# A change to a kernel

A Trainium2 kernel in raw Bass. Each change is traced through the code before it is run; then its result is given, and at the end why.

## The inputs

From the reference program:

~~~python
D_MODEL = 1024
BATCH = 1
SEQ = 1024
DEPTH = 1
D_CONV = D_MODEL // 2
D_ATTN = D_MODEL - D_CONV
D_MIX = D_CONV + D_ATTN
HEAD_DIM = 64
N_HEADS = D_ATTN // HEAD_DIM
CONV_GROUPS = D_CONV // HEAD_DIM
CONV_WIDTH = 3
ROPE_DIM = HEAD_DIM // 4
ROPE_THETA = 500000.0
N_IDX_HEADS = 8
IDX_DIM = 64
TOPK_MAX = 256
Q_BLOCK = 128
EPS = 1e-6
kernel_name = "hybrid_conv_dsa_parallel_heads"
SPLIT_SIZES = [D_CONV, D_CONV, D_CONV, D_CONV,
               D_ATTN, D_ATTN, D_ATTN, D_ATTN,
               N_IDX_HEADS * IDX_DIM, IDX_DIM, N_IDX_HEADS]
D_IN = sum(SPLIT_SIZES)
_drawn_inputs = setup_inputs
def setup_inputs(seed: int = 0) -> dict:
    key = jax.random.key(seed)
    ks = jax.random.split(key, 14)
    f32 = jnp.float32
    x = jax.random.normal(ks[0], (BATCH, SEQ, D_MODEL), f32)
    c = jax.random.normal(ks[1], (BATCH, D_MODEL), f32)
    offsets = jax.random.randint(ks[2], (BATCH, 1), 0, 1024, dtype=jnp.int32)
    positions = (jnp.arange(SEQ, dtype=jnp.int32)[None, :] + offsets).astype(jnp.int32)
    w_ada = jax.random.normal(ks[3], (D_MODEL, 3 * D_MODEL), f32) * (0.5 * D_MODEL ** -0.5)
    b_ada = jax.random.normal(ks[4], (3 * D_MODEL,), f32) * 0.1
    norm_in = 1.0 + 0.05 * jax.random.normal(ks[5], (D_MODEL,), f32)
    w_in = jax.random.normal(ks[6], (D_MODEL, D_IN), f32) * (D_MODEL ** -0.5)
    conv_w = jax.random.normal(ks[7], (CONV_WIDTH, D_CONV), f32) * (CONV_WIDTH ** -0.5)
    conv_b = jax.random.normal(ks[8], (D_CONV,), f32) * 0.02
    gn_conv = 1.0 + 0.05 * jax.random.normal(ks[9], (D_CONV,), f32)
    gn_attn = 1.0 + 0.05 * jax.random.normal(ks[10], (D_ATTN,), f32)
    w_out = jax.random.normal(ks[11], (D_MIX, D_MODEL), f32) * (D_MIX ** -0.5)
    norm_f = 1.0 + 0.05 * jax.random.normal(ks[12], (D_MODEL,), f32)
    return {"x": x, "c": c, "positions": positions, "w_ada": w_ada, "b_ada": b_ada,
            "norm_in": norm_in, "w_in": w_in, "conv_w": conv_w, "conv_b": conv_b,
            "gn_conv": gn_conv, "gn_attn": gn_attn, "w_out": w_out, "norm_f": norm_f}
def setup_inputs(seed=0):
    import zlib
    import numpy as np
    out = dict(_drawn_inputs(seed))
    spreads = {}
    factors = {'conv_b': 8.0, 'gn_conv': 7.071, 'gn_attn': 7.071}
    for name, (base, spread) in spreads.items():
        noise = np.random.default_rng([zlib.crc32(name.encode()), seed]).standard_normal(out[name].shape)
        drawn = base * np.exp(spread * noise) if base else spread * noise
        out[name] = __import__('jax').numpy.asarray(drawn.astype(out[name].dtype))
    for name, factor in factors.items():
        out[name] = (out[name] * factor).astype(out[name].dtype)
    return out
~~~

## The kernel

This version passes the check below. Parts that the changes do not touch are left out, as marked.

~~~python
from contextlib import ExitStack
import numpy as np
import concourse.bass as bass
from concourse import mybir
P = 128
D = 1024
S = 1024
KT = D // P
NB = S // P
HD = 64
NH = 8
NIH = 8
NT = 4
# ... lines 14 to 16 left out
HALF = 512
EPS = 1e-6
# ... lines 19 to 32 left out
V_CW, V_CB, V_GC, V_GA = 32, 44, 48, 52
V_FREQ, V_SIGN, V_EPS, V_COLS = 56, 57, 58, 64
def two_pi_parts():
    left, parts = 2 * np.pi, []
    for _ in range(3):
# ... lines 38 to 41 left out
UNITS = ([("ik", 0)] + [("aq", t) for t in range(NT)] + [("iq", t) for t in range(NT)]
         + [("ak", t) for t in range(NT)] + [("av", t) for t in range(NT)]
         + [(s, t) for t in range(NT) for s in ("cc", "cu", "cb", "cz")] + [("az", t) for t in range(NT)])
NU = len(UNITS)
# ... lines 46 to 49 left out
    after = {
        ("aq", 0): [("iwt", 0)],
        ("aq", 3): [("gate", 0)],
        ("ak", 2): [("idx", 2), ("idx", 3)],
        ("ak", 3): [("idx", 4), ("idx", 5), ("idx", 6), ("idx", 7)],
        ("av", 2): [("vt", 0)],
# ... lines 56 to 70 left out
SCORES_IN = {UNIT[("ak", 3)]: (2, 8), UNIT[("av", 0)]: (4, 0), UNIT[("av", 1)]: (6, 0)}
HL_POOL = (2, 5)
IDX_BLOCKS = range(TOPK // P, NB)
NI = len(IDX_BLOCKS)
# ... lines 75 to 85 stand in the diff
    with ExitStack() as ctx:
        base = 16512
        used = [0]
        def at(name, shape, dt, kb):
            off = base + int(kb * 1024)
            assert off % 32 == 0
            return nc.alloc_sbuf_tensor_at(name, shape, dt, offset=off)
        def sem(name):
            return ctx.enter_context(nc.semaphore(name))
        arena = ctx.enter_context(nc.sbuf_tensor("arena", [P, 207 * 256], F32))
        hH = at("hH", [P, KT, S], F32R, 0)
        hL = at("hL", [P, KT, S], F32R, 32)
# ... lines 98 to 101 left out
        bias = at("bias", [P, 36 * P], BF16, 92)
        score = at("score", [P, 33 * P], F32, 93.5)
        identF = at("identF", [P, P], F32, 110)
        pairs = at("pairs", [P, P], F32, 110.5)
        vec = at("vec", [P, V_COLS], F32, 111.5)
# ... lines 107 to 145 left out
        VV = at("VV", [P, NB, NH, 2 * HD], F32R, 113)
# ... lines 147 to 154 left out
        azs = at("azs", [P, NT, S], F32, 170)
        yconv = at("yconv", [P, NT, S], F32, 189)
        qs = [at(f"qs{i}", [P, S], F32R, kb) for i, kb in enumerate((145, 157))]
        ks1 = [at(f"ks1_{i}", [P, S], F32R, kb) for i, kb in enumerate((149, 161))]
        ks2 = [at(f"ks2_{i}", [P, S], F32R, kb) for i, kb in enumerate((153, 165))]
# ... lines 160 to 172 stand in the diff
        gw = at("gw", [P, 4, D], F32, 113)
        gacc = at("gacc", [P, D], F32, 129)
        bgate = at("bgate", [1, D], F32, 133)
        grow = at("grow", [1, D], F32, 137)
        gate = at("gate", [P, D], F32, 106)
        yH = [at(f"yH{i}", [P, KT, P], F32R, kb) for i, kb in enumerate((145, 153, 161, 113))]
        yL = [at(f"yL{i}", [P, KT, P], F32R, kb) for i, kb in enumerate((149, 157, 165, 117))]
# ... lines 180 to 182 left out
        te = at("te", [P, 2, D], F32, 137)
        ps = ctx.enter_context(nc.psum_tensor("ps", [P, 8, HALF], F32))
        def two(b):
            return ps[:, b:b + 2, :].rearrange("p b n -> p (b n)")
        dx = nc.dram_tensor("rope_x", [3, NH, ROPE, S], F32).ap()
# ... lines 188 to 193 stand in the diff
        s_wa = [sem(f"s_wa{i}") for i in range(4)]
        s_ones = sem("s_ones"); s_csilu = sem("s_csilu"); s_sumsq = sem("s_sumsq")
# ... lines 196 to 202 left out
        s_unit = sem("s_unit"); s_evac = sem("s_evac")
# ... lines 204 to 214 left out
        s_cvp = sem("s_cvp"); s_cvd = sem("s_cvd"); s_cvr = sem("s_cvr"); s_cvn = sem("s_cvn")
        s_pad = sem("s_pad")
        s_wo = sem("s_wo"); s_woH = sem("s_woH"); s_woL = sem("s_woL"); s_woLd = sem("s_woLd")
        s_stack = [sem(f"s_stack{i}") for i in range(2)]
# ... lines 219 to 228 stand in the diff
        s_yH = sem("s_yH"); s_yL = sem("s_yL"); s_op = sem("s_op"); s_og = sem("s_og")
        s_xe = [sem("s_xe0"), sem("s_xe1")]
# ... lines 231 to 244 left out
        def chunks(sb):
            return [(j, max(0, j - 4 * sb)) for j in range(4 * sb + 4)]
        CH = [(h, sb, j, c) for h in range(NH) for sb in range(2) for j, c in chunks(sb)]
# ... lines 248 to 269 stand in the diff
            engine.tensor_tensor(hlL[m % 2][:], T[sec][:, t, :], hlH[m % 2][:].bitcast(F32),
                                 ALU.subtract).then_inc(s_splL, 1)
        def low_h(engine, waits, kt, done):
            waits.wait_ge(s_h, kt + 1)
            waits.wait_ge(s_hH, kt + 1)
            engine.tensor_tensor(hL[:, kt, :], xT[:, kt, :], hH[:, kt, :].bitcast(F32), ALU.subtract).then_inc(done, 1)
        block = ctx.enter_context(nc.Block())
        @block.sync
        def _(sp):
# ... lines 279 to 342 left out
            for kind, n in SCHEDULE:
# ... lines 344 to 373 left out
                if UNITS[n] in (("iq", 2), ("ak", 2), ("cu", 0)):
# ... lines 375 to 383 stand in the diff
                if h >= 2:
                    sp.wait_ge(s_lg, NB * (h - 1))
                t, r = h // 2, rows(h)
                for i, dst in enumerate((qs, ks1, ks2)):
                    for half in range(2):
# ... lines 389 to 405 stand in the diff
                if b + 2 < NB:
# ... lines 407 to 411 left out
        def _(pe):
# ... lines 413 to 428 left out
            def unit(n):
# ... lines 430 to 438 left out
                for half in range(2):
                    out = ps[0:m, 2 * (n % 2) + half, :]
                    cols = slice(HALF * half, HALF * half + HALF)
                    for kt in range(KT):
                        if n == 0 and half == 0:
                            pe.wait_ge(s_hH, kt + 1)
                            if kt in HL_POOL:
                                pe.wait_ge(s_hLp, HL_POOL.index(kt) + 1)
                            else:
                                pe.wait_ge(s_hL, kt + 1 - sum(k < kt for k in HL_POOL))
# ... lines 449 to 459 stand in the diff
                if u == 0:
# ... lines 461 to 473 left out
            for kind, n in SCHEDULE:
# ... lines 475 to 496 left out
                elif kind == "cn":
# ... lines 498 to 500 left out
                    else:
                        pe.wait_ge(s_cvd, n)
# ... lines 503 to 544 stand in the diff
                g = 2 * h + sb
                pe.wait_ge(s_pl, k + 1)
                if k == 0:
                    pe.wait_ge(s_vv, NT)
                if j == 0 and g >= 2:
                    pe.wait_ge(s_o, g - 1)
                out = ps[:, 6 + sb, P * c:HALF]
                pe.matmul(out, VV[:, j, h, :], phH[:, k % NPH, P * c:HALF], start=(j == 0), stop=False, skip_group_check=True)
# ... lines 553 to 615 stand in the diff
            for b in range(4, NB):
                out_part(b, 0)
                out_part(b, 1)
        @block.scalar
        def _(act):
            A = nc.scalar.activation
# ... lines 622 to 644 left out
            def evacuate(n):
# ... lines 646 to 681 left out
                elif sec == "az":
                    A(azs[:, t, :], src, ACT.Silu).then_inc(s_evac, 1)
            def taps(t):
                act.wait_ge(s_cvs, t + 1)
                A(conv0[:], convs[:, 2:2 + S], ACT.Identity, bias=vec[:, V_CB + t:V_CB + t + 1],
                  scale=vec[:, V_CW + 8 + t:V_CW + 9 + t]).then_inc(s_cvt, 1)
# ... lines 688 to 693 stand in the diff
            A(tabS[:], ang[:], ACT.Sin).then_inc(s_trig, 1)
            A(turns[:], ang[:], ACT.Abs).then_inc(own_act, 1)
            act.wait_ge(s_red, 2)
# ... lines 697 to 702 stand in the diff
                    sec, t = UNITS[n]
# ... lines 704 to 734 left out
                if (kind, n) in SPLITS:
                    sec = SPLITS[(kind, n)]
                    for t in range(NT):
                        m = NT * SECT[sec] + t
                        if t == 0:
                            act.wait_ge(s_back, 16 + 32 * (SECT[sec] + 1))
# ... lines 741 to 760 stand in the diff
                act.wait_ge(s_pv, last_chunk(g) + 1)
# ... lines 762 to 816 stand in the diff
                    high(b + 4, 1)
# ... lines 818 to 820 left out
                A(oe[:, b % 2, :], te[:, b % 2, :], ACT.Square, accum_out=fin[:, b:b + 1]).then_inc(s_fsq, 1)
# ... lines 822 to 824 left out
        def _(dve):
# ... lines 826 to 991 left out
            dve.wait_ge(s_vones, 3)
# ... lines 993 to 1006 stand in the diff
                r = rows(h)
                dve.wait_ge(s_tmp, g + 1)
                v.tensor_tensor(ya[r, h // 2, HALF * sb:HALF * sb + HALF], ps[r, 6 + sb, :], tmp[r, :], ALU.add).then_inc(s_o, 1)
            def square_den(t):
                dve.wait_ge(s_exp, 2 * NB * (t + 1))
                if t:
                    dve.wait_ge(s_dt, t)
                v.tensor_tensor(dsq[:], den[:, t, :, :], den[:, t, :, :], ALU.mult).then_inc(s_dsq, 1)
# ... lines 1015 to 1035 stand in the diff
            def low_y(b, part):
                dve.wait_ge(s_yH, Y_AT[(b, part)] + 1)
                k = slice(NT * part, NT * part + NT)
                v.tensor_tensor(yL[b % Y_SLOTS][:, k, :], (yconv, ya)[part][:, :, P * b:P * b + P],
# ... lines 1040 to 1078 stand in the diff
                dve.wait_ge(s_op, b + 1)
                if b >= 2:
                    dve.wait_ge(s_fin, b - 1)
                v.tensor_tensor(te[:, b % 2, :], two(2 * (b % 4)), gate[:], ALU.mult).then_inc(s_og, 1)
                dve.wait_ge(s_og, b + 1)
                dve.wait_ge(s_xe[b % 2], 16 * (b // 2 + 1))
                v.tensor_tensor(te[:, b % 2, :], te[:, b % 2, :], xe[:, b % 2, :], ALU.add).then_inc(s_res, 1)
                if b + 4 < NB:
                    low_y(b + 4, 0)
                    low_y(b + 4, 1)
                dve.wait_ge(s_fsq, b + 1)
                v.tensor_scalar(fin[:, b:b + 1], fin[:, b:b + 1], 1.0 / D, EPS, ALU.mult, ALU.add).then_inc(s_fv, 1)
# ... lines 1091 to 1096 left out
        def _(pool):
# ... lines 1098 to 1107 left out
            for kind, n in SCHEDULE:
# ... lines 1109 to 1154 left out
                if kind == "vt":
                    for e in range(2):
# ... lines 1157 to 1159 left out
                        mm = g.tensor_tensor(VV[:, :, 2 * n + e, o:o + HD], vfull[:, :, 2 * n + e, o:o + HD],
                                             VV[:, :, 2 * n + e, HD - o:2 * HD - o].bitcast(F32), ALU.subtract)
                    mm.then_inc(s_vv, 1)
# ... lines 1163 to 1197 stand in the diff
    def columns(v):
        return np.asarray(v).reshape(-1, P).T
    w_in = np.asarray(w_in)
# ... lines 1201 to 1204 left out
    for at, v in ((V_C, c), (V_NORM, norm_in), (V_BSH, b_ada[:D]), (V_BSC, b_ada[D:2 * D]), (V_CW, conv_w),
                  (V_CB, conv_b), (V_GC, gn_conv), (V_GA, gn_attn)):
# ... lines 1207 to 1212 left out
    arrays = {
        "x": x, "positions": positions, "w_ada": w_ada, "w_out": w_out, "norm_f": norm_f, "b_gate": b_ada[2 * D:],
        "w_ik": w_in[:, 4608:4680].reshape(KT, P, 72).transpose(1, 0, 2),
# ... lines 1216 to 1223 stand in the diff
    aps = {k: nc.dram_tensor("in_" + k, arrays["in_" + k].shape, mybir.dt.from_np(arrays["in_" + k].dtype),
                             kind="ExternalInput").ap() for k in INPUTS}
    aps["out"] = nc.dram_tensor("out", (1, S, D), F32, kind="ExternalOutput").ap()
    build(nc, aps)
    return run_bass_kernel_spmd(nc, [arrays], core_ids=[0]).results[0]["out"]
~~~

## The check

Each version is built for the chip and then run in the instruction-level simulator with its race detector on. The run must end, and the outputs must be finite and agree with the reference within bounds. A version can fail by a data race, a semaphore race, a deadlock, NaN or inf, wrong values, a read of memory that it has not written, or a refusal by the build. The simulator fills memory that was never written with NaN and refuses most reads of bytes that still belong to an earlier tile.

## Change 1, to the kernel above

~~~diff
--- before.py
+++ after.py
@@ -75,11 +75,37 @@
 HALVINGS = 10
 NPH = 3
 PV_LAG = 2
-EXP_LAG = 1
+STEPS = 12
+LOGITS_AT = (4, 11, 13, 16, 18, 21, 23, 26)
+MAX_AT = (6, 11, 14, 16, 17, 22, 23, 25)
+EXP_AT = (10, 14, 17, 17, 22, 24, 27, 30)
+FIRST_LOGITS, FIRST_MAX, FIRST_EXP = (-1, 0, 2, 5), (-1, 1, 3, 5), (0, 2, 4, 6)
+TMP_AT, OUT_AT = 4, 5
+LAST = 2 * STEPS * (NH - 1)
+DSQ_AT = {24 * (2 * t + 1) + (9 if t < NT - 1 else 7): t for t in range(NT)}
+DENS_AT = {24 * (2 * t + 1) + (11 if t < NT - 1 else 9): t for t in range(NT)}
+KEEP_AT = {24 * (2 * t + 1) + (13 if t < NT - 1 else 11): t for t in range(NT)}
+SUMS_AT = {24 * (2 * t + 2) + 11 + 4 * half: (t, half) for t in range(NT - 1) for half in range(2)}
+SUMS_AT[LAST + 17] = (NT - 1, 0)
+GATE_AT = {24 * (2 * t + 2) + 12: t for t in range(NT - 1)}
+ADD_AT = {24 * (2 * t + 2) + 13 + 4 * half: (t, half) for t in range(NT - 1) for half in range(2)}
+ADD_AT[LAST + 19] = (NT - 1, 0)
+OUT_HIGH_AT = {24 * (2 + ct) + 15: ct for ct in range(4)}
+EARLY_PARTS = {3: 2, 4: 2, 5: 2, 6: 2, 7: 2, 8: 2, 10: 2, 11: 2}
+def places(at, first):
+    out = {}
+    for i, x in enumerate(first):
+        out.setdefault(x, []).append(4 + i)
+    for h in range(1, NH):
+        for i, x in enumerate(at):
+            out.setdefault(2 * STEPS * (h - 1) + x, []).append(NB * h + i)
+    return out
+LOGITS = places(LOGITS_AT, FIRST_LOGITS)
+MAXES = places(MAX_AT, FIRST_MAX)
+EXPS = places(EXP_AT, FIRST_EXP)
 Y_SLOTS = 4
 Y_ORDER = [(b, 0) for b in range(4)] + [(b, 1) for b in range(4)] + [(b, part) for b in range(4, NB) for part in range(2)]
 Y_AT = {y: n for n, y in enumerate(Y_ORDER)}
-EARLY_OUT = {1: (0, 1), 2: (2, 3)}
 LATE_OUT = (4, 5, 6, 7)
 LATE_DVE = (5, 7)
 def build(nc, a):
@@ -160,13 +186,11 @@
         prob = [at("prob0", [P, 10 * P], F32, 101), at("prob1", [P, 26 * P], F32, 16)]
         phH = at("phH", [P, NPH, HALF], F32R, 80)
         phL = at("phL", [P, 2, HALF], F32R, 86)
-        dexp = at("dexp", [16, 4, P], F32, 90)
         tmp = at("tmp", [P, HALF], F32, 29)
         nmx = at("nmx", [P, NB * NH], F32, 111.75)
         den = at("den", [P, NT, 2, NB], F32, 112.75)
         dsq = at("dsq", [P, 2, NB], F32, 112)
-        sel = at("sel", [16, P], F32, 169)
-        delta = at("delta", [16, NB], F32, 188)
+        dden = at("dden", [P, S], F32, 106)
         dT = at("dT", [16, P], F32, 188.25)
         ya = at("ya", [P, NT, S], F32, 64)
         ysq = [at(f"ysq{i}", [P, HALF], F32, kb) for i, kb in enumerate((186, 205))]
@@ -188,6 +212,7 @@
         dp = nc.dram_tensor("rope_partner", [3, NH, ROPE, S], F32).ap()
         dr = nc.dram_tensor("rope_rotated", [3, NH, ROPE, S], F32).ap()
         dgate = nc.dram_tensor("gate_row", [D], F32).ap()
+        dd = nc.dram_tensor("den_rows", [NT, 16, P], F32).ap()
         dqk = nc.dram_tensor("qk_halves", [2, 2, NT, P, S], F32).ap()
         s_const = sem("s_const"); s_pos = sem("s_pos")
         s_x = [sem(f"s_x{t}") for t in range(NB)]
@@ -219,10 +244,10 @@
         s_vh = sem("s_vh"); s_vv = sem("s_vv")
         s_lg = sem("s_lg"); s_mx = sem("s_mx"); s_exp = sem("s_exp")
         s_tp = sem("s_tp"); s_ph = sem("s_ph"); s_pl = sem("s_pl"); s_pv = sem("s_pv")
-        s_tmp = sem("s_tmp"); s_o = sem("s_o"); s_delta = sem("s_delta")
-        s_dsq = sem("s_dsq"); s_dt = sem("s_dt"); s_dc = sem("s_dc"); s_dx = sem("s_dx")
+        s_tmp = sem("s_tmp"); s_o = sem("s_o")
+        s_dsq = sem("s_dsq"); s_dt = sem("s_dt"); s_dc = sem("s_dc"); s_dout = sem("s_dout"); s_din = sem("s_din")
         s_ysq = sem("s_ysq"); s_yss = sem("s_yss"); s_yln = sem("s_yln"); s_yrs = sem("s_yrs")
-        s_yn = sem("s_yn"); s_ya = sem("s_ya")
+        s_yg = sem("s_yg"); s_add = sem("s_add"); s_ya = sem("s_ya")
         s_gw = [sem(f"s_gw{i}") for i in range(4)]
         s_gacc = sem("s_gacc"); s_gp = sem("s_gp"); s_grow = sem("s_grow"); s_gout = sem("s_gout")
         s_gate = sem("s_gate"); s_nf = sem("s_nf"); s_bg = sem("s_bg")
@@ -248,22 +273,18 @@
         CH_AT = {u[:3]: n for n, u in enumerate(CH)}
         def last_chunk(g):
             return CH_AT[(g // 2, g % 2, 4 * (g % 2) + 3)]
-        DENS, SUMS = -1, -2
-        SLOTS = []
-        for h in range(NH):
-            for sb in range(2):
-                SLOTS += [(h, sb, j) for j, _ in chunks(sb)]
-                if h % 2 == 0 and h and sb == 0:
-                    SLOTS.append((h // 2 - 1, DENS, 0))
-                if h % 2 == 0 and h and sb == 1:
-                    SLOTS += [(h // 2 - 1, SUMS, half) for half in range(2)]
-        SLOTS += [(NT - 1, DENS, 0)] + [(NT - 1, SUMS, half) for half in range(2)]
-        SLOT_AT = {u: n for n, u in enumerate(SLOTS)}
+        TMPS = {2 * last_chunk(g) + 2 + TMP_AT: g for g in range(2 * NH - 1)}
+        OUTS = {2 * last_chunk(g) + 2 + OUT_AT: g for g in range(2 * NH - 1)}
         def prob_of(sb, b):
             o = sum(4 * sb + x + 1 for x in range(b)) * P
             return prob[sb][:, o:o + (4 * sb + b + 1) * P]
-        def slot_bank(u):
-            return 4 + SLOT_AT[u] % 2
+        def logit_bank(u):
+            n = (u % NB + 1) * P
+            return ps[:, 4 + u, 0:n] if u < 4 else two(2 * (u % 2))[:, 0:n]
+        def sums_bank(t, half):
+            if t < NT - 1:
+                return (1, 3)[half]
+            return (3, 7)[half]
         def section_low(engine, waits, sec, t):
             m = NT * SECT[sec] + t
             waits.wait_ge(s_splH, m + 1)
@@ -375,9 +396,17 @@
                     spill({"iq": "aq", "ak": "iq", "cu": "ak"}[sec])
             sp.wait_ge(s_cvn, NT)
             sp.wait_ge(s_mask, NI)
-            sp.dma_start(gate[:], dgate.rearrange("(o n) -> o n", o=1).broadcast_to([P, D])).then_inc(s_gate, 16)
             for i in range(2):
                 sp.wait_ge(s_spill[i], 16 * (4 * 2 + 4 * 4))
+            def spread_den(t):
+                sp.wait_ge(s_dc, t + 1)
+                sp.dma_start(dd[t], dT[:]).then_inc(s_dout, 16)
+                sp.wait_ge(s_dout, 16 * (t + 1))
+                if t:
+                    sp.wait_ge(s_add, 2 * t)
+                for e in range(2):
+                    sp.dma_start(dden[HD * e:HD * e + HD, :],
+                                 dd[t, NB * e:NB * e + NB, :].rearrange("(o b) n -> o (b n)", o=1).broadcast_to([HD, S])).then_inc(s_din, 16)
             for h in range(NH):
                 if h == 2:
                     sp.wait_ge(s_unit, NU)
@@ -389,17 +418,19 @@
                         part = half if i == 0 else i - 1
                         sp.dma_start(dst[h % 2][HD * half:HD * half + HD, :].bitcast(F32),
                                      dqk[min(i, 1), part, t, r, :]).then_inc(s_stack[h % 2], 16)
-                if h == 0:
-                    sp.dma_start(sel[:], a["sel"]).then_inc(s_delta, 16)
-                    sp.dma_start(delta[:], a["delta"]).then_inc(s_delta, 16)
                 if h == 2:
                     for ct in range(KT):
                         sp.dma_start(wo[:, ct, :], a["w_out"][P * ct:P * ct + P, :]).then_inc(s_wo, 16)
-            sp.wait_ge(s_tp, len(CH))
+                if h >= 3 and h % 2:
+                    spread_den((h - 3) // 2)
+            sp.wait_ge(s_tp, last_chunk(2 * NH - 2) + 1)
             sp.dma_start(normf[:], a["norm_f"].rearrange("(o n) -> o n", o=1).broadcast_to([P, D])).then_inc(s_nf, 16)
-            sp.wait_ge(s_pv, len(CH))
+            spread_den(NT - 1)
+            sp.wait_ge(s_pv, CH_AT[(NH - 1, 1, 3)] + 1)
             for b in range(2):
                 sp.dma_start(xe[:, b, :], a["x"][0, P * b:P * b + P, :]).then_inc(s_xe[b], 16)
+            sp.wait_ge(s_add, 2 * NT)
+            sp.dma_start(gate[:], dgate.rearrange("(o n) -> o n", o=1).broadcast_to([P, D])).then_inc(s_gate, 16)
             for b in range(NB):
                 sp.wait_ge(s_fin, b + 1)
                 sp.dma_start(a["out"][0, P * b:P * b + P, :], oe[:, b % 2, :]).then_inc(s_out[b % 2], 16)
@@ -449,11 +480,37 @@
                         pe.matmul(out, wH[:, n % 2, kt, 0:m], hH[:, kt, cols], start=(kt == 0), stop=False)
                         pe.matmul(out, wH[:, n % 2, kt, 0:m], hL[:, kt, cols], start=False, stop=False)
                         mm = pe.matmul(out, wL[:, n % 2, kt, 0:m], hH[:, kt, cols], start=False, stop=(kt == KT - 1))
+                        if n == NU - 1 and half == 1 and 2 <= kt < 6:
+                            logits(kt - 2)
                         at_step = KT * half + kt + 1
                         while b and at_step > first and scored * (2 * KT - first) < 2 * NIH * (at_step - first):
                             index_scores(b + scored // NIH, scored % NIH)
                             scored += 1
                 mm.then_inc(s_unit, 1)
+            def logits(u):
+                h, i = u // NB, u % NB
+                if i == 0:
+                    pe.wait_ge(s_stack[h % 2], 96 * (h // 2 + 1))
+                n = (i + 1) * P
+                if u == 0:
+                    pe.wait_ge(s_cvd, NT)
+                if u == 4:
+                    pe.wait_ge(s_evac, NU - 1)
+                if u == 5:
+                    pe.wait_ge(s_evac, NU)
+                if u >= 6:
+                    pe.wait_ge(s_exp, u - 1)
+                if h >= 2 and h % 2 == 0 and i == 5:
+                    pe.wait_ge(s_dc, h // 2)
+                if h >= 3 and h % 2 == 1 and i in (4, 5):
+                    pe.wait_ge(s_add, h - 3 + i - 3)
+                dst = logit_bank(u)
+                q = qs[h % 2][:, P * i:P * i + P]
+                for o in range(0, n, HALF):
+                    e = min(n, o + HALF)
+                    pe.matmul(dst[:, o:e], q, ks1[h % 2][:, o:e], start=True, stop=False)
+                    mm = pe.matmul(dst[:, o:e], q, ks2[h % 2][:, o:e], start=False, stop=True)
+                mm.then_inc(s_lg, 1)
             def index_scores(i, h):
                 n = (i + 1) * P
                 u = NIH * (i - 2) + h
@@ -503,42 +560,14 @@
                     for half in range(2):
                         mm = pe.matmul(ps[:, 4 + half, :], pairs[:], conv0[:, HALF * half:HALF * half + HALF], start=True, stop=True)
                     mm.then_inc(s_cvp, 1)
-            def logits(u):
-                h, i = u // NB, u % NB
-                if i == 0:
-                    pe.wait_ge(s_stack[h % 2], 96 * (h // 2 + 1))
-                n = (i + 1) * P
-                if u == 0:
-                    pe.wait_ge(s_evac, NU)
-                if u >= 2:
-                    pe.wait_ge(s_exp, u - 1)
-                dst = two(2 * (u % 2))
-                q = qs[h % 2][:, P * i:P * i + P]
-                for o in range(0, n, HALF):
-                    e = min(n, o + HALF)
-                    pe.matmul(dst[:, o:e], q, ks1[h % 2][:, o:e], start=True, stop=False)
-                    mm = pe.matmul(dst[:, o:e], q, ks2[h % 2][:, o:e], start=False, stop=True)
-                mm.then_inc(s_lg, 1)
-            def slot(use):
-                n = SLOT_AT[use]
-                if n < 2:
-                    pe.wait_ge(s_cvd, NT)
-                else:
-                    x, kind, y = SLOTS[n - 2]
-                    if kind == DENS:
-                        pe.wait_ge(s_dc, x + 1)
-                    elif kind == SUMS:
-                        pe.wait_ge(s_yln, 2 * x + y + 1)
-                    else:
-                        pe.wait_ge(s_pl, CH_AT[(x, kind, y)] + 1)
-                return slot_bank(use)
             def turn(k):
                 h, sb, j, c = CH[k]
                 if j == 0:
                     pe.wait_ge(s_exp, NB * h + 4 * sb + 4)
-                bank = slot((h, sb, j))
+                if k >= 2:
+                    pe.wait_ge(s_pl, k - 1)
                 for b in range(c, 4):
-                    mm = pe.transpose(ps[:, bank, P * b:P * b + P], prob_of(sb, b)[:, P * j:P * j + P], identF[:])
+                    mm = pe.transpose(ps[:, 4 + k % 2, P * b:P * b + P], prob_of(sb, b)[:, P * j:P * j + P], identF[:])
                 mm.then_inc(s_tp, 1)
             def values(k):
                 h, sb, j, c = CH[k]
@@ -553,63 +582,77 @@
                 pe.matmul(out, VV[:, j, h, :], phL[:, k % 2, P * c:HALF], start=False, stop=(j == 4 * sb + 3),
                           skip_group_check=True).then_inc(s_pv, 1)
             def denominators(t):
-                bank = slot((t, DENS, 0))
                 pe.wait_ge(s_dsq, t + 1)
-                pe.transpose(ps[0:16, bank, 0:P], dsq[:].rearrange("p e b -> p (e b)"), identF[:]).then_inc(s_dt, 1)
-            def group_sums(t):
-                pe.wait_ge(s_ysq, t + 1)
+                pe.transpose(ps[0:16, 3, 0:P], dsq[:].rearrange("p e b -> p (e b)"), identF[:]).then_inc(s_dt, 1)
+            def group_sums(t, half):
+                pe.wait_ge(s_ysq, 2 * t + half + 1)
+                if t < NT - 1:
+                    pe.wait_ge(s_exp, NB * (2 * t + 2) + 7 + half)
+                elif half == 0:
+                    pe.wait_ge(s_dc, NT)
+                else:
+                    pe.wait_ge(s_o, 2 * NH)
+                pe.matmul(ps[:, sums_bank(t, half), :], pairs[:], ysq[half][:], start=True, stop=True).then_inc(s_yss, 1)
+            def out_step(b, part, half, ct):
+                n = Y_AT[(b, part)]
+                if half == 0 and ct == NT * part:
+                    pe.wait_ge(s_yH, n + 1)
+                    pe.wait_ge(s_yL, n + 1)
+                if part == 0 and ct == 0:
+                    if b >= 4:
+                        pe.wait_ge(s_og, b - 3)
+                    elif b == 0:
+                        pe.wait_ge(s_exp, NB * NH - 1)
+                    elif b == 1:
+                        pe.wait_ge(s_exp, NB * NH)
+                        if half:
+                            pe.wait_ge(s_add, 2 * NT - 1)
+                    elif b == 2:
+                        pe.wait_ge(s_pl, len(CH))
+                    elif half == 0:
+                        pe.wait_ge(s_o, 2 * NH - 1)
+                    else:
+                        pe.wait_ge(s_add, 2 * NT)
+                if b == 0 and half == 0:
+                    pe.wait_ge(s_woH, ct + 1)
+                    if ct in LATE_DVE:
+                        pe.wait_ge(s_woLd, LATE_DVE.index(ct) + 1)
+                    else:
+                        pe.wait_ge(s_woL, ct + 1 - sum(x < ct for x in LATE_DVE))
+                out = ps[:, 2 * (b % 4) + half, :]
+                cols = slice(HALF * half, HALF * half + HALF)
+                pe.matmul(out, yH[b % 4][:, ct, :], hH[:, ct, cols], start=(ct == 0), stop=False)
+                pe.matmul(out, yH[b % 4][:, ct, :], hL[:, ct, cols], start=False, stop=False)
+                mm = pe.matmul(out, yL[b % 4][:, ct, :], hH[:, ct, cols], start=False, stop=(ct == KT - 1))
+                if half == 1 and ct == KT - 1:
+                    mm.then_inc(s_op, 1)
+            def out_part(b, part):
                 for half in range(2):
-                    bank = slot((t, SUMS, half))
-                    pe.wait_ge(s_dx, 2 * t + half + 1)
-                    pe.matmul(ps[:, bank, :], pairs[:], ysq[half][:], start=True, stop=False)
-                    pe.matmul(ps[:, bank, :], sel[:], dexp[:].rearrange("p b n -> p (b n)"), start=False, stop=True).then_inc(s_yss, 1)
-            for u in range(4):
+                    for ct in range(NT * part, NT * part + NT):
+                        out_step(b, part, half, ct)
+            for u in LOGITS[-1]:
                 logits(u)
-            done = 0
-            for g in range(2 * NH):
-                h, sb = g // 2, g % 2
-                every = 2 if sb else 1
-                ks = [CH_AT[(h, sb, j)] for j, _ in chunks(sb)]
-                for x, k in enumerate(ks):
-                    turn(k)
-                    if k >= PV_LAG:
-                        values(k - PV_LAG)
-                    if x % every == 0 and 4 * (g + 1) + x // every < NB * NH:
-                        logits(4 * (g + 1) + x // every)
-                if h % 2 == 0 and h and sb == 0:
-                    denominators(h // 2 - 1)
-                if h % 2 == 0 and h and sb == 1:
-                    group_sums(h // 2 - 1)
+            early = 0
+            for k in range(len(CH)):
+                turn(k)
+                for u in LOGITS.get(2 * k, ()):
+                    logits(u)
+                if k >= PV_LAG:
+                    values(k - PV_LAG)
+                for u in LOGITS.get(2 * k + 1, ()):
+                    logits(u)
+                if 2 * k + 1 in DENS_AT:
+                    denominators(DENS_AT[2 * k + 1])
+                if 2 * k + 1 in SUMS_AT:
+                    group_sums(*SUMS_AT[2 * k + 1])
+                if k >= LAST // 2:
+                    for _ in range(EARLY_PARTS.get(k % STEPS, 0)):
+                        out_step(early // 8, 0, early // 4 % 2, early % 4)
+                        early += 1
             for k in range(len(CH) - PV_LAG, len(CH)):
                 values(k)
-            def out_part(b, part):
-                n = Y_AT[(b, part)]
-                pe.wait_ge(s_yH, n + 1)
-                pe.wait_ge(s_yL, n + 1)
-                if part == 0 and b >= 4:
-                    pe.wait_ge(s_og, b - 3)
-                for half in range(2):
-                    out = ps[:, 2 * (b % 4) + half, :]
-                    cols = slice(HALF * half, HALF * half + HALF)
-                    for ct in range(NT * part, NT * part + NT):
-                        if (b, half) == (0, 0):
-                            pe.wait_ge(s_woH, ct + 1)
-                            if ct in LATE_DVE:
-                                pe.wait_ge(s_woLd, LATE_DVE.index(ct) + 1)
-                            else:
-                                pe.wait_ge(s_woL, ct + 1 - sum(x < ct for x in LATE_DVE))
-                        pe.matmul(out, yH[b % 4][:, ct, :], hH[:, ct, cols], start=(ct == 0), stop=False)
-                        pe.matmul(out, yH[b % 4][:, ct, :], hL[:, ct, cols], start=False, stop=False)
-                        mm = pe.matmul(out, yL[b % 4][:, ct, :], hH[:, ct, cols], start=False, stop=(ct == KT - 1))
-                if part:
-                    mm.then_inc(s_op, 1)
-            out_part(0, 0)
-            denominators(NT - 1)
-            out_part(1, 0)
-            group_sums(NT - 1)
-            pe.wait_ge(s_yln, 2 * NT)
-            pe.wait_ge(s_o, 2 * NH)
             out_part(2, 0)
+            group_sums(NT - 1, 1)
             out_part(3, 0)
             for b in range(4):
                 out_part(b, 1)
@@ -688,6 +731,16 @@
                 A(conv1[:], convs[:, 1:1 + S], ACT.Copy, scale=vec[:, V_CW + 4 + t:V_CW + 5 + t]).then_inc(s_cvt, 1)
                 act.wait_ge(s_cvy, 2 * t + 1)
                 A(conv1[:], convs[:, 0:S], ACT.Copy, scale=vec[:, V_CW + t:V_CW + 1 + t]).then_inc(s_cvt, 1)
+            def weights(u):
+                h, i = u // NB, u % NB
+                sb = i // 4
+                act.wait_ge(s_mx, u + 1)
+                if u == 4:
+                    act.wait_ge(s_unit, NU)
+                if h:
+                    act.wait_ge(s_tp, CH_AT[(h - 1, sb, i)] + 1)
+                A(prob_of(sb, i % 4), logit_bank(u), ACT.Exp, bias=nmx[:, u:u + 1], scale=-1.0,
+                  accum_out=den[:, h // 2, h % 2, i:i + 1]).then_inc(s_exp, 1)
             evacuate(0)
             split_high(2)
             act.wait_ge(s_red, 1)
@@ -697,6 +750,9 @@
             A(tabC[:], turns[:], ACT.Sin).then_inc(s_trig, 1)
             for kind, n in SCHEDULE[1:]:
                 if kind == "unit":
+                    if n == NU - 1:
+                        for u in range(4):
+                            weights(u)
                     evacuate(n)
                     if n + 2 < NU and n != EARLY:
                         split_high(n + 2)
@@ -741,20 +797,12 @@
                         if m >= 2:
                             act.wait_ge(s_spill[m % 2], 64 * (m // 2))
                         A(hlH[m % 2][:], T[sec][:, t, :], ACT.Copy).then_inc(s_splH, 1)
-            def weights(u):
-                h, i = u // NB, u % NB
-                sb = i // 4
-                act.wait_ge(s_mx, u + 1)
-                if i % 4 == 0 and h:
-                    act.wait_ge(s_tp, last_chunk(2 * (h - 1) + sb) + 1)
-                A(prob_of(sb, i % 4), two(2 * (u % 2))[:, 0:(i + 1) * P], ACT.Exp, bias=nmx[:, u:u + 1], scale=-1.0,
-                  accum_out=den[:, h // 2, h % 2, i:i + 1]).then_inc(s_exp, 1)
             def split_prob(k):
                 h, sb, j, c = CH[k]
                 act.wait_ge(s_tp, k + 1)
                 if k >= NPH:
                     act.wait_ge(s_pv, k - NPH + 1)
-                A(phH[:, k % NPH, P * c:HALF], ps[:, slot_bank((h, sb, j)), P * c:HALF], ACT.Copy).then_inc(s_ph, 1)
+                A(phH[:, k % NPH, P * c:HALF], ps[:, 4 + k % 2, P * c:HALF], ACT.Copy).then_inc(s_ph, 1)
             def other_half(g):
                 h, sb = g // 2, g % 2
                 r, d = rows(h), rows(h + 1)
@@ -762,55 +810,68 @@
                 if g >= 1:
                     act.wait_ge(s_o, g)
                 A(tmp[r, :], ps[d, 6 + sb, :], ACT.Copy).then_inc(s_tmp, 1)
-            def pair_rstd(t):
-                for half in range(2):
-                    act.wait_ge(s_yss, 2 * t + half + 1)
-                    A(ysq[half][:], ps[:, slot_bank((t, SUMS, half)), :], ACT.Ln, scale=1.0 / HD).then_inc(s_yln, 1)
-                for half in range(2):
-                    act.wait_ge(s_yln, 2 * t + half + 1)
-                    A(ysq[half][:], ysq[half][:], ACT.Exp, scale=-0.5).then_inc(s_yrs, 1)
+            def pair_cols(t, half):
+                return azs[:, t, :] if half is None else azs[:, t, HALF * half:HALF * half + HALF]
+            def pair_log(t, half=None):
+                act.wait_ge(s_add, 2 * t + (half if half is not None else 1) + 1)
+                z = pair_cols(t, half)
+                A(z, z, ACT.Ln, scale=1.0 / HD).then_inc(s_yln, 1)
+            def pair_root(t, half=None):
+                act.wait_ge(s_yln, t + (half or 0) + 1)
+                z = pair_cols(t, half)
+                A(z, z, ACT.Exp, scale=-0.5).then_inc(s_yrs, 1)
             def out_high(ct):
                 act.wait_ge(s_wo, 16 * KT)
+                if ct == LATE_OUT[0]:
+                    act.wait_ge(s_tp, len(CH))
+                if ct == LATE_OUT[-1]:
+                    act.wait_ge(s_o, 2 * NH)
                 A(hH[:, ct, :], wo[:, ct, :], ACT.Copy).then_inc(s_woH, 1)
             def high(b, part):
                 if b >= Y_SLOTS and part == 0:
                     act.wait_ge(s_op, b - Y_SLOTS + 1)
+                elif part == 0 and b < 3:
+                    act.wait_ge(s_lg, NB * NH)
+                elif part == 0:
+                    act.wait_ge(s_pv, CH_AT[(NH - 1, 1, 1)] + 1)
                 if part:
-                    act.wait_ge(s_ya, NT)
+                    act.wait_ge(s_ya, NT if b < 4 else NT + 1)
                 A(yH[b % Y_SLOTS][:, NT * part:NT * part + NT, :], (yconv, ya)[part][:, :, P * b:P * b + P], ACT.Copy).then_inc(s_yH, 1)
-            for u in range(4):
-                weights(u)
-            for g in range(2 * NH):
-                h, sb = g // 2, g % 2
-                every = 2 if sb else 1
-                ks = [CH_AT[(h, sb, j)] for j, _ in chunks(sb)]
-                todo = [4 * (g + 1) + x for x in range(4) if 4 * (g + 1) + x < NB * NH]
-                for x, k in enumerate(ks):
-                    split_prob(k)
-                    if x == 2 and g:
-                        other_half(g - 1)
-                    if x >= EXP_LAG and (x - EXP_LAG) % every == 0 and todo:
-                        weights(todo.pop(0))
-                for u in todo:
-                    weights(u)
-                if sb == 0:
-                    for ct in EARLY_OUT.get(h - 2, ()):
-                        out_high(ct)
-                if h % 2 == 0 and h and sb == 1:
-                    pair_rstd(h // 2 - 1)
-            high(0, 0)
-            high(1, 0)
+            for k in range(len(CH)):
+                for x in (2 * k, 2 * k + 1):
+                    if x % 2:
+                        split_prob(k)
+                    for u in EXPS.get(x, ()):
+                        weights(u)
+                    if x in TMPS:
+                        other_half(TMPS[x])
+                    if x in OUT_HIGH_AT:
+                        out_high(OUT_HIGH_AT[x])
+                if k == LAST // 2 + 3:
+                    high(0, 0)
+                if k == LAST // 2 + 4:
+                    high(1, 0)
+                if k == LAST // 2 + 6:
+                    pair_log(0)
+                if k == LAST // 2 + 7:
+                    pair_log(1)
+                if k == LAST // 2 + 8:
+                    pair_log(2)
+                if k == LAST // 2 + 9:
+                    high(2, 0)
+                if k == LAST // 2 + 10:
+                    pair_log(NT - 1, 0)
+            for t in range(NT - 1):
+                pair_root(t)
+            pair_root(NT - 1, 0)
             other_half(2 * NH - 1)
-            for ct in LATE_OUT[:2]:
-                out_high(ct)
-            act.wait_ge(s_pv, len(CH))
-            high(2, 0)
             high(3, 0)
-            pair_rstd(NT - 1)
-            for ct in LATE_OUT[2:]:
+            for ct in LATE_OUT:
                 out_high(ct)
             for b in range(4):
                 high(b, 1)
+            pair_log(NT - 1, 1)
+            pair_root(NT - 1, 1)
             for b in range(NB):
                 if b + 4 < NB:
                     high(b + 4, 0)
@@ -993,14 +1054,14 @@
             def row_max(u):
                 i = u % NB
                 dve.wait_ge(s_lg, u + 1)
-                src = two(2 * (u % 2))[:, 0:(i + 1) * P]
+                src = logit_bank(u)
                 v.tensor_tensor_reduce(src, src, bias_of(i), -ATT_SCALE, 3.0e38, ALU.add, ALU.min, nmx[:, u:u + 1]).then_inc(s_mx, 1)
             def low_prob(k):
                 h, sb, j, c = CH[k]
                 dve.wait_ge(s_ph, k + 1)
                 if k >= 2:
                     dve.wait_ge(s_pv, k - 1)
-                v.tensor_tensor(phL[:, k % 2, P * c:HALF], ps[:, slot_bank((h, sb, j)), P * c:HALF],
+                v.tensor_tensor(phL[:, k % 2, P * c:HALF], ps[:, 4 + k % 2, P * c:HALF],
                                 phH[:, k % NPH, P * c:HALF].bitcast(F32), ALU.subtract).then_inc(s_pl, 1)
             def head_out(g):
                 h, sb = g // 2, g % 2
@@ -1015,21 +1076,25 @@
             def keep_den(t):
                 dve.wait_ge(s_dt, t + 1)
                 if t:
-                    dve.wait_ge(s_dx, 2 * t)
-                v.tensor_copy(dT[:], ps[0:16, slot_bank((t, DENS, 0)), 0:P]).then_inc(s_dc, 1)
-            def spread_den(t, half):
-                if (t, half) == (0, 0):
-                    dve.wait_ge(s_delta, 32)
-                dve.wait_ge(s_dc, t + 1)
-                if 2 * t + half:
-                    dve.wait_ge(s_yss, 2 * t + half)
-                src = dT[:].rearrange("p (o n) -> p o n", o=1).broadcast_to([16, 4, P])
-                m = delta[:, 4 * half:4 * half + 4].rearrange("p (b o) -> p b o", o=1).broadcast_to([16, 4, P])
-                v.tensor_tensor(dexp[:], src, m, ALU.mult).then_inc(s_dx, 1)
-            def pair_gate(t):
-                dve.wait_ge(s_yn, t + 1)
-                v.scalar_tensor_tensor(ya[:, t, :], ya[:, t, :], vec[:, V_GA + t:V_GA + t + 1], azs[:, t, :],
-                                       ALU.mult, ALU.mult).then_inc(s_ya, 1)
+                    dve.wait_ge(s_dout, 16 * t)
+                v.tensor_scalar(dT[:], ps[0:16, 3, 0:P], HD * EPS, None, ALU.mult).then_inc(s_dc, 1)
+            def pair_gate(t, half=None):
+                dve.wait_ge(s_ysq, 2 * t + (half if half is not None else 1) + 1)
+                cols = slice(0, S) if half is None else slice(HALF * half, HALF * half + HALF)
+                v.scalar_tensor_tensor(ya[:, t, cols], ya[:, t, cols], vec[:, V_GA + t:V_GA + t + 1], azs[:, t, cols],
+                                       ALU.mult, ALU.mult).then_inc(s_yg, 1)
+            def pair_add(t, half):
+                dve.wait_ge(s_yss, 2 * t + half + 1)
+                dve.wait_ge(s_din, 32 * (t + 1))
+                dve.wait_ge(s_yg, t + (half if t == NT - 1 else 0) + 1)
+                cols = slice(HALF * half, HALF * half + HALF)
+                v.tensor_tensor(azs[:, t, cols], ps[:, sums_bank(t, half), :], dden[:, cols], ALU.add).then_inc(s_add, 1)
+            def pair_scale(t, half=None):
+                n = t + (half or 0)
+                dve.wait_ge(s_yrs, n + 1)
+                dve.wait_ge(s_yg, n + 1)
+                cols = slice(0, S) if half is None else slice(HALF * half, HALF * half + HALF)
+                v.tensor_tensor(ya[:, t, cols], ya[:, t, cols], azs[:, t, cols], ALU.mult).then_inc(s_ya, 1)
             def low_out(ct):
                 dve.wait_ge(s_woH, ct + 1)
                 v.tensor_tensor(hL[:, ct, :], wo[:, ct, :], hH[:, ct, :].bitcast(F32), ALU.subtract).then_inc(s_woLd, 1)
@@ -1040,39 +1105,44 @@
                                 yH[b % Y_SLOTS][:, k, :].bitcast(F32), ALU.subtract).then_inc(s_yL, 1)
             for u in range(4):
                 row_max(u)
-            for g in range(2 * NH):
-                h, sb = g // 2, g % 2
-                every = 2 if sb else 1
-                ks = [CH_AT[(h, sb, j)] for j, _ in chunks(sb)]
-                for x, k in enumerate(ks):
-                    low_prob(k)
-                    if x == 2 and g:
-                        head_out(g - 1)
-                    if x % every == 0 and 4 * (g + 1) + x // every < NB * NH:
-                        row_max(4 * (g + 1) + x // every)
-                if h % 2 == 0 and h and sb == 0:
-                    t = h // 2 - 1
-                    square_den(t)
-                    keep_den(t)
-                    spread_den(t, 0)
-                if h % 2 == 0 and h and sb == 1:
-                    spread_den(h // 2 - 1, 1)
-                if h in (3, 5, 7) and sb == 0:
-                    pair_gate(h // 2 - 1)
-            low_y(0, 0)
-            low_y(1, 0)
+            for u in MAXES[-1]:
+                row_max(u)
+            for k in range(len(CH)):
+                for x in (2 * k, 2 * k + 1):
+                    if x % 2:
+                        low_prob(k)
+                    for u in MAXES.get(x, ()):
+                        row_max(u)
+                    if x in OUTS:
+                        head_out(OUTS[x])
+                    if x in DSQ_AT:
+                        square_den(DSQ_AT[x])
+                    if x in KEEP_AT:
+                        keep_den(KEEP_AT[x])
+                    if x in GATE_AT:
+                        pair_gate(GATE_AT[x])
+                    if x == LAST + 17:
+                        pair_gate(NT - 1, 0)
+                    if x in ADD_AT:
+                        pair_add(*ADD_AT[x])
+                if k == LAST // 2 + 3:
+                    low_y(0, 0)
+                if k == LAST // 2 + 5:
+                    low_y(1, 0)
+                if k == LAST // 2 + 10:
+                    low_y(2, 0)
+            for t in range(NT - 1):
+                pair_scale(t)
+            pair_scale(NT - 1, 0)
             head_out(2 * NH - 1)
-            square_den(NT - 1)
-            keep_den(NT - 1)
-            spread_den(NT - 1, 0)
+            low_y(3, 0)
             low_out(5)
-            low_y(2, 0)
-            low_y(3, 0)
-            spread_den(NT - 1, 1)
+            pair_gate(NT - 1, 1)
+            pair_add(NT - 1, 1)
             low_out(7)
-            pair_gate(NT - 1)
             for b in range(4):
                 low_y(b, 1)
+            pair_scale(NT - 1, 1)
             dve.wait_ge(s_gate, 16)
             dve.wait_ge(s_nf, 16)
             for b in range(NB):
@@ -1163,35 +1233,31 @@
                 if SPLITS.get((kind, n)) == "ak":
                     for t in range(NT):
                         section_low(g, pool, SPLITS[(kind, n)], t)
-            def pair_square(t):
-                pool.wait_ge(s_o, 4 * (t + 1))
-                for half in range(2):
-                    z = ya[:, t, HALF * half:HALF * half + HALF]
-                    if t:
-                        pool.wait_ge(s_yn, t)
-                    mm = g.tensor_tensor(ysq[half][:], z, z, ALU.mult)
-                mm.then_inc(s_ysq, 1)
-            def pair_scale(t):
-                for half in range(2):
-                    z = ya[:, t, HALF * half:HALF * half + HALF]
-                    pool.wait_ge(s_yrs, 2 * t + half + 1)
-                    mm = g.tensor_tensor(z, z, ysq[half][:], ALU.mult)
-                mm.then_inc(s_yn, 1)
+            def pair_square(t, half):
+                pool.wait_ge(s_o, 4 * t + half + 3)
+                if t:
+                    pool.wait_ge(s_yss, 2 * t + half - 1)
+                z = ya[:, t, HALF * half:HALF * half + HALF]
+                g.tensor_tensor(ysq[half][:], z, z, ALU.mult).then_inc(s_ysq, 1)
             def out_low(ct):
                 pool.wait_ge(s_woH, ct + 1)
                 g.tensor_tensor(hL[:, ct, :], wo[:, ct, :], hH[:, ct, :].bitcast(F32), ALU.subtract).then_inc(s_woL, 1)
-            pair_square(0)
-            pair_scale(0)
-            for ct in range(4):
-                out_low(ct)
-            for t in range(1, NT):
-                pair_square(t)
-                if t == NT - 1:
-                    out_low(4)
-                pair_scale(t)
+            pair_square(0, 0)
+            pair_square(0, 1)
+            out_low(0)
+            out_low(1)
+            pair_square(1, 0)
+            out_low(2)
+            pair_square(1, 1)
+            out_low(3)
+            pair_square(2, 0)
+            pair_square(2, 1)
+            pair_square(NT - 1, 0)
+            pair_square(NT - 1, 1)
+            out_low(4)
             out_low(6)
 INPUTS = ("x", "positions", "w_ada", "w_out", "norm_f", "b_gate", "w_ik", "w_units", "vecs", "ident_f",
-          "pairs", "sel", "delta")
+          "pairs")
 def kernel(x, c, positions, w_ada, b_ada, norm_in, w_in, conv_w, conv_b, gn_conv, gn_attn, w_out, norm_f):
     import concourse.bacc as bacc
     from concourse.bass_utils import run_bass_kernel_spmd
@@ -1216,8 +1282,6 @@
         "w_units": tiles.reshape(NU - 1, KT, P, P).transpose(0, 2, 1, 3),
         "vecs": vecs, "ident_f": np.eye(P, dtype=np.float32),
         "pairs": (group[:, None] == group[None, :]).astype(np.float32),
-        "sel": np.where(np.arange(16)[:, None] // NB == np.arange(P)[None, :] // HD, HD * EPS, 0.0).astype(np.float32),
-        "delta": (np.arange(16)[:, None] % NB == np.arange(NB)[None, :]).astype(np.float32),
     }
     arrays = {"in_" + k: np.ascontiguousarray(arrays[k]) for k in INPUTS}
     nc = bacc.Bacc("TRN2", target_bir_lowering=False, num_devices=1)
~~~

### Trace

1. Hunks in order.
- Constants: step tables LOGITS, MAXES, EXPS, DSQ_AT, DENS_AT, KEEP_AT, SUMS_AT, GATE_AT, ADD_AT. LAST = 168, len(CH) = 96.
- SBUF: dexp, sel and delta removed; `dden` at 106–110 KiB, the bytes of `gate`.
- DRAM `dd` [4,16,128]; semaphores s_dout, s_din, s_yg, s_add.
- `logit_bank`: banks 4–7 for u<4, else 0–1 or 2–3. `sums_bank`: 1, 3, 7.
- SP: `spread_den`; gate load moved behind s_add; earlier normf and xe loads.
- PE: logits 0–3 inside the last unit; transposes on bank 4+k%2; denominators on bank 3; `out_step`.
- ACT: `weights` moved with a new s_tp wait; pair_log and pair_root on azs; new waits in `high` and `out_high`.
- DVE: keep_den, pair_gate, pair_add, pair_scale.
- Pool: pair_square per half. Two inputs dropped.

2. Early logits. NU = 33, and unit 32 uses banks 0–1 and unit 31 banks 2–3. Logits 0–3 go to banks 4–7 behind `s_cvd >= NT`, and u=4 and u=5 wait on s_evac 32+... `NU - 1` = 32 covers evacuations 0–31; `NU` = 33 covers all. But u=4 uses `two(0)`, banks 0–1, which unit 32 writes (`2 * (n % 2)` = 0), and u=5 uses banks 2–3 (unit 31).

3. Is unit 32's bank free when logits(4) writes it? `LOGITS[-1]` = [4], issued right after the schedule. Its waits are `s_evac >= NU - 1` = 32 only; `u >= 6` does not apply. UNITS counts 1 + 4·4 + 16 + 4 = 37, so step 2's NU = 33 is wrong. With NU = 37, the last unit is 36, still even, banks 0–1; unit 35 has banks 2–3. The wait is s_evac ≥ 36. With one increment per unit, 36 is reached after evacuate(35), before evacuate(36).

4. The count against the passing code: the removed line was `if u == 0: pe.wait_ge(s_evac, NU)` ahead of writes to banks 0–3, and the printed az branch increments s_evac by 1. That fits one increment per unit with 37 as the total. Does the parity follow n? `out = ps[0:m, 2 * (n % 2) + half, :]` gives n=36 banks 0 and 1. The execution order is SCHEDULE's, whose tail is not printed. The new code treats n = NU−1 as last: ACT runs `weights(0..3)` before `evacuate(n)` at n = 36, and `weights(4)` waits `s_unit >= NU`. The lines of `evacuate` that form `src` are left out; the printed write bank is the evidence.

5. Following it through. ACT's order at n=36: weights(0..3), then evacuate(36), which reads banks 0–1 into azs[:,3,:] with Silu once the unit completes. PE finishes unit 36's matmuls and reaches logits(4). s_evac = 36 is met by evacuate(35), which precedes weights(0) and evacuate(36) on ACT. logits(4), n = 640, issues `start=True` matmuls to bank 0 columns 0:512 and bank 1 columns 0:128. No wait on PE puts this after evacuate(36): s_stack is waited only at i==0, s_exp only for u≥6. Any remaining schedule items after unit 36 (SCHEDULE lines left out) could add a wait; the printed ones are iwt, gate, idx and vt, placed after early units, and cn, which had to finish before logits(0) by `s_cvd >= NT`. So PE's write to banks 0–1 and ACT's read of the same banks are unordered. The Trainium skill, "PSUM — Partial Sum Buffer", states that a TensorE write and a ScalarE read on one bank × quadrant at once raise a collision and give wrong data. The two waits fit the opposite assignment: u=4 needs 37 and u=5 needs 36.

6. DVE side of the same place. `row_max(4)` (MAXES[-1]) waits only `s_lg >= 5` and writes banks 0–1 in place; this too is unordered with evacuate(36). `weights(4)` comes after evacuate(36) on ACT, too late to protect it.

7. Banks 4–7 handed over. turn(0) writes bank 4 after `s_exp >= 4`, which covers weights(0..3) reading banks 4–7; values(0) on bank 6 follows turn(0) on PE. Those reads are finished by then.

8. Deadlock test, first head. PE: logits(4) at −1, turn(0), logits(5) at 0, turn(1), logits(6) at 2 needs s_exp ≥ 5. ACT runs weights(4) at x=0, needing s_mx 5 from DVE at −1. weights(5) at x=2 needs row_max(5) at x=1, after low_prob(0). logits(7) at 5 needs s_exp 6, given at x=2. turn(4) needs s_exp 8: weights(7) at x=6 needs row_max(7) at x=5, after low_prob(2), which needs s_pv ≥ 1; values(0) is issued at k=2. The chain resolves.

9. prob reuse, h=1. weights(8) at x=10 waits `s_tp >= CH_AT[(0,0,0)]+1` = 1. Block i is read by turns j ≤ i%4 (sb 0) or j ≤ i (sb 1), since `b in range(c,4)`. For i=7 the wait is s_tp ≥ 12, at x=30. The last reader is named correctly.

10. Bank 3, t=0. denominators at x=35: logits(15) at 26, weights(15) at 30, square_den at 33 waits s_exp ≥ 16, so bank 3 has been read. logits(17) and (19) are odd but n = 256 and 512 stay in bank 2; logits(21) waits `s_dc >= 1`. Sums at x=59 on bank 1 wait s_exp ≥ 23 (weights(22)); x=63 on bank 3 waits 24. logits(28) and (29) wait s_add 1 and 2. Each use of the bank has a wait.

11. dden chain. `dd[t]` is written after s_dc, read after `s_dout >= 16(t+1)`; dT is rewritten after `s_dout >= 16t`. `s_din >= 32(t+1)` is the full count, and the next pair is issued only after `s_add >= 2t`. dden overlaps `score` (93.5–110), dead by `s_mask >= NI`; prob0 ends at 106. gate loads after s_add ≥ 8.

12. Tail. pair_log(3,0) at k=94 needs s_add 7, given at x=187 (k=93). `high(b,1)` for b<4 waits s_ya 4 and reads columns below 512, scaled by pair_scale(3,0). s_yln for (3,1) is 5, matching five logs. Early out_steps on banks 0–3 wait s_exp 63 and 64, and s_add 7 for bank 3. xe at 137 region and normf offsets are left out, so those earlier loads are not judged.

13. Weighing. The first fault met is logits(4) writing banks 0–1 behind `s_evac >= 36` while evacuate(36) still has to read them; no printed wait orders the pair on any schedule. It precedes everything in steps 7–12. The doubt lies in the unprinted body of `evacuate` and SCHEDULE's tail, where an extra s_evac increment or order could shift the count. The forecast is a PSUM data race.

Verdict before the run: it fails with a data race (chance of passing: 17 in 100).

### Result

The version failed with a data race.

~~~text
PsumBankConflict: PSUM bank conflict (core 0): Activation READ(ps) and the earlier PE WRITE(ps) both use PSUM bank 0, partitions 0-31, and nothing orders them: the earlier instruction is PE instruction #2076 and engine Activation is only synchronized with PE instructions through #2074.
Prior Instruction I-2784 :  PE Matmult out=[dt.float32@ps_set:[[4096, 128], [1, 512]]] in=[dt.float32r@ks2_0_108_set:[[1024, 128], [1, 512]], dt.float32r@qs0_104_set+512:[[1024, 128], [1, 128]]] start_tensor_calc=False stop_tensor_calc=True tile_size=(128, 128) tile_position=(0, 0) 
Current Instruction I-4725 : ACT Activation wait:S[s_unit]>=37 out=[dt.float32@azs_102_set+3072:[[4096, 128], [1, 1024]]] in=[dt.float32@ps_set:[[4096, 128], [1, 1024]], 0, 1, 0] func=ActivationFunctionType.Silu  update:S[s_evac]++1
~~~

## Trying a fix

Step 5 found it. PE #2076 reads `qs0` at offset 512, so it belongs to `logits(4)`; Activation's Silu, waiting `s_unit` 37, is unit 36's evacuation, synchronized only through #2074. Only `logits(4)` needs `s_evac >= NU`; PE's program order then covers `logits(5)`.

~~~diff
--- before.py
+++ after.py
@@ -496,6 +496,4 @@
                     pe.wait_ge(s_cvd, NT)
                 if u == 4:
-                    pe.wait_ge(s_evac, NU - 1)
-                if u == 5:
                     pe.wait_ge(s_evac, NU)
                 if u >= 6:
~~~

With `s_evac >= 37`, `logits(4)` writes bank 0 only after the Silu has read it, and `row_max(4)` follows through `s_lg`. No cycle appears: `weights(0)` to `weights(3)` depend on logits issued inside unit 36, so ACT reaches its evacuation without `logits(4)`. Banks 1, 3 and 7 recount correctly later on. The remaining risk is a second fault behind the first, above all in left-out offsets such as `normf` and `xe`. Chance of passing: 77 in 100.

The patched version failed with a data race.

~~~text
RaceCondition: Single-core race (core 0)
WRITE(qs0_104) without proper synchronization with prior op READ(qs0_104) which is PE instruction #2102, but this WRITE is only synchronized with PE instructions through #2097. The current op is SDMA packets on HWDGE queue of SP (qSPDynamicHW) engines 0,1,2,3,4,5,6,7,8,9,10,11,12,13,14,15 (#150 on engine 0).
Prior Instruction I-2818 :  PE Matmult out=[dt.float32@ps_set+1536:[[4096, 128], [1, 512]]] in=[dt.float32r@ks1_0_106_set+512:[[1024, 128], [1, 512]], dt.float32r@qs0_104_set+896:[[1024, 128], [1, 128]]] start_tensor_calc=True stop_tensor_calc=False tile_size=(128, 128) tile_position=(0, 0) 
[cut]
~~~

### A second try, on top of the first

The bank 0 conflict is gone; a second fault shows. PE #2102 reads `qs0` at 896 into bank 3: `logits(7)`'s third matmul. SP's write is likely the `h == 2` refill behind `s_lg >= 8`; the message is cut. `FIRST_LOGITS` puts `logits(7)` at 5, `LOGITS_AT` puts `logits(8)` at 4, so the eighth increment comes from `logits(8)`. Its second matmul being #2097, `values(0)` takes two, and `logits(7)`'s third is #2102. `row_max(7)` is also released too early. The count needs index order: place 4 for `logits(7)` serves, as `places` lists first-head entries first. Later heads are ordered, 26 before 28; `MAXES` and `EXPS` also. Raising SP's wait would leave `row_max(7)` wrong.

~~~diff
--- before.py
+++ after.py
@@ -80,5 +80,5 @@
 MAX_AT = (6, 11, 14, 16, 17, 22, 23, 25)
 EXP_AT = (10, 14, 17, 17, 22, 24, 27, 30)
-FIRST_LOGITS, FIRST_MAX, FIRST_EXP = (-1, 0, 2, 5), (-1, 1, 3, 5), (0, 2, 4, 6)
+FIRST_LOGITS, FIRST_MAX, FIRST_EXP = (-1, 0, 2, 4), (-1, 1, 3, 5), (0, 2, 4, 6)
 TMP_AT, OUT_AT = 4, 5
 LAST = 2 * STEPS * (NH - 1)
~~~

`logits(7)` now precedes `logits(8)`, so `s_lg >= 8` covers both the refill of `qs0` and `row_max(7)`. At place 4, `logits(7)` needs `s_exp` 6 from place 2 and `logits(8)` needs 7 from `weights(6)` at place 4, whose maximum stands at 3; neither waits on `values(0)`, so no cycle forms. The other counters rise in index order. Left-out offsets behind the tail's early loads remain the main risk. Chance of passing: 80 in 100.

The patched version passed the check.

The pass confirms both patches together: the bank 0 conflict and the `qs0` race are gone in the simulator. The patched version was not run on a chip. No run tested the `FIRST_LOGITS` line without the `s_evac` line. Both cure their fault. With the first, `logits(4)` follows unit 36's evacuation, as its banks demand. `logits(5)`, which needs only `s_evac >= 36`, follows it too, as it did behind the change's own wait.

## Why change 1 failed

The Trainium skill, "PSUM — Partial Sum Buffer", requires a semaphore between a TensorE write and a ScalarE read on one bank × quadrant. Before the change, `logits(0)` waited for `s_evac >= NU`, so every later logits write followed the last evacuation.

A run on a chip can go wrong. Overlap raises a collision, mostly with wrong reads, and without overlap the Silu can read logits instead of the az projection (not run).

The second fault has its own rule: `s_lg >= n` counts increments and does not tell which block made them. It covers blocks 0 to n − 1 only if the first n increments are theirs. The loops before the change kept to that by index order, with `logits(4 * (g + 1) + ...)` rising from one group to the next. The printed part of the second message names no wait, but the refill of `qs0` at `h == 2` waits for `s_lg >= 8`, and moving `logits(7)` alone ended the race.

The trace in hindsight. Steps 3 and 5 decided the first fault, and both hold. Step 2's "NU = 33" is false. The value is 1 + 16 + 16 + 4 = 37, as step 3 corrected, so the last two units are 36 and 35, not 32 and 31.

Steps 4, 5 and 13 left a doubt over the left-out body of `evacuate` and the tail of SCHEDULE. The first message settles it: the Silu reads 1024 columns from the start of bank 0 and increments `s_evac` by 1, with nothing ordering the logits matmul after it.

Step 8 placed `logits(7)` at 5 but left out `logits(8)`, which `LOGITS_AT` puts at 4. It tested the first head for deadlock and not for the order of the `s_lg` increments, so the second fault went unseen.

Step 12 left the xe and normf offsets unjudged. Its "xe at 137 region" has no printed support: the buffers printed at 137 are `te` and `grow`. The patched version passed with those loads as they stood.

To carry over. When a blanket wait such as `s_evac >= NU` is split into per-use waits, count the units and match each threshold to the last evacuation that reads the banks which that use overwrites. When step tables replace a loop, check, above all where two tables meet, that the first n increments are still those that each wait for n stands for.
